# A change to a kernel

A Trainium2 kernel in raw Bass. Each change is traced through the code before it is run; then its result is given, and at the end why.

## The inputs

From the reference program:

~~~python
D_MODEL = 1024
BATCH = 1
SEQ = 256
DEPTH = 2
HEAD_DIM = 64
HEADS_A = 8
HEADS_B = 8
HEADS_C = 8
WIDTH = HEADS_A * HEAD_DIM
N_BRANCH = 3
ROPE_DIM = HEAD_DIM // 4
ROPE_THETA = 500000.0
MOBA_BLOCK = 256
MOBA_TOPK = 3
MOBA_Q_CHUNK = 32
IDX_HEADS = 8
IDX_DIM = 64
DSA_TOPK_MAX = 256
Q_BLOCK = 128
RMS_EPS = 1e-6
SECTION_SIZES = (
    WIDTH, WIDTH, WIDTH, WIDTH,
    WIDTH, WIDTH, WIDTH, WIDTH,
    WIDTH, WIDTH, WIDTH, WIDTH,
    IDX_HEADS * IDX_DIM, IDX_DIM, IDX_HEADS,
    HEADS_C,
    N_BRANCH * D_MODEL,
)
D_IN = sum(SECTION_SIZES)
SPLIT_POINTS = tuple(int(v) for v in np.cumsum(SECTION_SIZES)[:-1])
GRID_W = 64
CTX_LEN = 256
N_FOURIER_GROUPS = 4
FOURIER_GROUP_DIM = D_MODEL // 8
FOURIER_WIDTH = N_FOURIER_GROUPS * FOURIER_GROUP_DIM
N_SGU_HEADS = 4
SGU_HEAD_DIM = D_MODEL // 8
SGU_WIDTH = N_SGU_HEADS * SGU_HEAD_DIM
CHUNK = 128
EVEN_IN_WIDTH = FOURIER_WIDTH + 2 * SGU_WIDTH
EVEN_OUT_WIDTH = FOURIER_WIDTH + SGU_WIDTH
NA_HEADS = 16
def setup_inputs(seed=0):
    out = dict(first_inputs(seed))
    for name, value in second_inputs(seed + 1).items():
        if name != "x":
            out[name + "_2"] = value
    return out
def setup_inputs(seed=0):
    import zlib
    import numpy as np
    out = dict(_drawn_inputs(seed))
    spreads = {}
    factors = {'norm_gain': 3.842,
     'even_b_s_2': 3.418,
     'odd_q_g_2': 8.0,
     'odd_k_g_2': 8.0,
     'odd_rpb_2': 38.052,
     'ffn_conv_b_2': 8.0}
    for name, (base, spread) in spreads.items():
        noise = np.random.default_rng([zlib.crc32(name.encode()), seed]).standard_normal(out[name].shape)
        drawn = base * np.exp(spread * noise) if base else spread * noise
        out[name] = __import__('jax').numpy.asarray(drawn.astype(out[name].dtype))
    for name, factor in factors.items():
        out[name] = (out[name] * factor).astype(out[name].dtype)
    return out
~~~

## The kernel

This version passes the check below. Parts that the changes do not touch are left out, as marked.

~~~python
from contextlib import ExitStack
import numpy as np
import concourse.bass as bass
from concourse import mybir
F32 = mybir.dt.float32
F32R = mybir.dt.float32r
ALU = mybir.AluOpType
ACT = mybir.ActivationFunctionType
AX = mybir.AxisListType
P = 128
D = 1024
KC = D // P
SEQ = 256
CTX = 256
DEPTH = 2
HD = 64
WIDTH = 512
Q_IDX0 = 12 * WIDTH
K_IDX0 = Q_IDX0 + 512
W_IDX0 = K_IDX0 + HD
MERGE0 = W_IDX0 + 16
D_FF = 2816
FC = D_FF // P
EPS = 1e-6
SCALE = HD ** -0.5
NEG = -1.0e30
FILL = -3.0e38
TAKEN = -3.4e38
TOPK = 64
DMA_SCRATCH = 16 * 1024
SBUF_BYTES = 224 * 1024
SLOTS = 4
UNIT = 2048
BANKS = 3
ADA_COL = 256
SUM_COL = 352
ADA_UNITS = 24
AHEAD = 2
ROWS = {}
# ... lines 40 to 44 left out
VROWS = 384
assert _n <= VROWS
def constants():
    t = {}
# ... lines 49 to 70 left out
    c = np.outer(i, i).astype(np.float64) * (2 * np.pi / P)
    t["dft_c"] = np.concatenate([np.cos(c), np.sin(c)], 1).astype(np.float32)
    a = np.outer(np.arange(SEQ), np.arange(SEQ)).astype(np.float64) * (2 * np.pi / SEQ)
    s = 1.0 / np.sqrt(SEQ * P)
# ... lines 75 to 83 left out
    t["window"] = np.ascontiguousarray(np.tile(win, (2, 4))[:, ::-1])
    return t
class Steps:
    def __init__(self, known=None):
        self.known = known or {}
        self.names = {}
        self.count = {"start": 0, "layer": 0, "end": 0}
        self.part = "start"
        self.layer = 0
    def step(self, *names):
        self.count[self.part] += 1
        for name in names:
            self.names[(self.part, name)] = self.count[self.part]
        return 1
    def total(self, part):
        return self.known.get(part, 0)
    def value(self, part, n):
        per = self.total("layer")
        if part == "start":
            return per + n
        if part == "layer":
            if self.part == "layer":
                return self.layer * per + (per + self.total("start") + n)
            return per + self.total("start") + (DEPTH - 1) * per + n
        return per + self.total("start") + DEPTH * per + n
    def latest(self, *names):
        if self.part == "end":
            return max(self.at(x.lstrip("<"), before=x[0] == "<") for x in names)
        n = [self.known.get(("layer", x.lstrip("<")), 0) - (self.total("layer") if x[0] == "<" else 0) for x in names]
        return self.layer * self.total("layer") + (self.total("layer") + self.total("start") + max(n))
    def at(self, name, before=False):
        if before and self.part == "layer":
            return self.layer * self.total("layer") + (self.total("start") + self.known.get(("layer", name), 0))
        for part in (self.part, "layer", "start"):
            if (part, name) in self.known and not (before and part == "end"):
                return self.value(part, self.known[(part, name)])
        assert not self.known, name
        return 1
    def last(self):
        return self.value(self.part, self.count[self.part])
    def learned(self):
        return {**self.names, **self.count}
SETS = {"a": 0, "b": 1, "c": 0}
UNSCALED = ("qi", "qa", "ka", "va", "vb", "qb", "kb")
def layer_units():
    units = [("qi", 0), ("qi", 1)]
    for s in ("qa", "ka", "va", "vb", "qb", "kb", "ga", "gb", "qc", "kc", "vc", "gc"):
        units += [(s, i) for i in range(2)]
    for n in range(2):
        for half in range(2):
            units += [("gate", n * 4 + half * 2), ("gate", n * 4 + half * 2 + 1), ("branch", n * 2 + half)]
    units += [("gate", i) for i in range(8, 12)] + [("branch", 4), ("branch", 5)]
    units += [("out", i) for i in range(4)]
    return units
BATCHES = [(x, qt, hg) for x in "iabc" for qt in range(2) for hg in range(2)]
def layer_order():
    order, ada = [], [0]
    def ada_unit(n=1):
        for _ in range(n):
            order.append(("ada", ada[0]))
            if ada[0]:
                order.append(("ada turn", ada[0] - 1))
            ada[0] += 1
    for n, (kind, i) in enumerate(layer_units()):
        order.append(("unit", kind, i))
        if n % 2 == 0:
            ada_unit()
        if n == 47:
            order.append(("ada turn", ADA_UNITS - 1))
        if n == 0:
            order.append(("sumsq",))
        if n == 4:
            order.append(("h", 1))
        if n in (7, 8):
            order.append(("h low", n - 7))
        k = (n - 4) // 2
        if n >= 4 and n % 2 == 0:
            if 4 <= k - 1 < len(BATCHES) and BATCHES[k - 1][1]:
                order.append(("turn", k - 1, 1))
            if k < len(BATCHES):
                order.append(("scores", k))
        if n >= 5 and n % 2 == 1:
            if 4 <= k - 1 < len(BATCHES):
                order.append(("values", k - 1))
            if 4 <= k < len(BATCHES):
                order.append(("turn", k, 0))
        if n == 1:
            order += [("spread",), ("small",), ("rope", "qi")]
        if n == 2:
            order += [("h", 0), ("small turn",), ("rope", "ki")]
        if n == 3:
            order.append(("csum",))
        if n in (3, 5):
            order.append(("rope", {3: "qa", 5: "ka"}[n]))
        if n in (11, 13):
            order.append(("rope", {11: "qb", 13: "kb"}[n]))
        if 6 <= n <= 9:
            order.append(("topk", 0, n - 6))
        if 14 <= n <= 17:
            order.append(("topk", 1, n - 14))
        if n in (42, 43):
            order += [("merged", 2 * (n - 42)), ("merged", 2 * (n - 42) + 1)]
        if n >= 44:
            order.append(("x gain", n - 44))
            order.append(("squares", n - 44))
            order.append(("sums", n - 44))
    assert ada[0] == ADA_UNITS
    return order
ORDER = layer_order()
UNITS = [(kind, i) for what, *rest in ORDER if what == "unit" for kind, i in [rest]]
assert len(UNITS) % SLOTS == 0
JOBS = {}
for _what, *_rest in ORDER:
    if _what == "ada":
        JOBS[("ada", _rest[0], 0)] = len(JOBS)
    elif _what == "unit":
        for _j in range(2 if _rest[0] == "branch" else 1):
            JOBS[(*_rest, _j)] = len(JOBS)
assert len(JOBS) % BANKS == 0
JOB_AT = {n: job for job, n in JOBS.items()}
def end_order():
    order = [("final norm",), ("ctx",)]
    def all_squares(tag):
        order.extend(("squares", tag, c) for c in range(KC))
        order.extend(("sums", tag, c) for c in range(KC))
    def units(kind, n):
        for i in range(n):
            order.append(("unit", kind, i))
    def units_before_norm(kind, first, n, per, tag):
        for i in range(n):
            order.append(("unit", kind, first + i))
            order.extend((what, tag, per * i + c) for what in ("squares", "sums") for c in range(per))
        order.append(("mod norm", int(tag[0]), int(tag[1])))
    def ffn(layer):
        for grp in range(2):
            for j in range(FC // 2):
                order.append(("unit", f"up{layer}", grp * (FC // 2) + j))
            order.append(("flush", layer, grp))
            if layer == 0 and grp == 1:
                units_before_norm("down0", KC, KC, 1, "10")
            else:
                for m in range(KC):
                    order.append(("unit", f"down{layer}", grp * KC + m))
    all_squares("00")
    order.append(("mod norm", 0, 0))
    units("vs", 2)
    order.append(("sgu weights",))
    order.append(("unit", "f", 0))
    order.append(("v norm",))
    order.append(("unit", "f", 1))
    order.append(("dft feature", 0))
    order.append(("unit", "u", 0))
    order.append(("dft time", 0))
    order.append(("dft feature", 1))
    order.append(("unit", "u", 1))
    order.append(("sgu", 0))
    for g in range(1, 4):
        order.append(("dft time", g))
        if g < 3:
            order.append(("dft feature", g + 1))
        order.append(("sgu", g))
    units_before_norm("eo", 0, 4, 2, "01")
    ffn(0)
    units("nq", 4)
    between = {"nk1": [("qk squares", "q", 0), ("qk squares", "q", 1)], "nk2": [("qk sum", "q", 0), ("qk sum", "q", 1)],
               "nk3": [("qk spread", "q")], "nv0": [("qk squares", "k", 0)],
               "nv1": [("qk sum", "k", 0), ("qk squares", "k", 1)], "nv2": [("qk sum", "k", 1)],
               "nv3": [("qk spread", "k")]}
    for kind in ("nk", "nv"):
        for i in range(4):
            order.append(("unit", kind, i))
            order += between.get(f"{kind}{i}", [])
    for b in range(20):
        if b < 16:
            order.append(("near scores", b))
        if 2 <= b <= 17:
            order.append(("near turn", b - 2))
        if b >= 4:
            order.append(("near split", b - 4))
        if 3 <= b <= 18:
            order.append(("near values", b - 3))
        if b < 16:
            order.append(("near exp", b))
    units_before_norm("wo", 0, 4, 2, "11")
    ffn(1)
    order.append(("finish",))
    return order
END = end_order()
END_UNITS = [(kind, i) for what, *rest in END if what == "unit" for kind, i in [rest]]
def end_jobs(kind):
    return 1 if kind in ("nq", "wo", "up1", "down0", "down1") else 2
END_JOBS = {}
for _kind, _i in END_UNITS:
    for _j in range(end_jobs(_kind)):
        END_JOBS[(_kind, _i, _j)] = len(END_JOBS)
END_JOB_AT = {n: job for job, n in END_JOBS.items()}
def end_evacuator(kind, j):
    if kind in ("f", "u", "vs", "nq", "nk", "nv"):
        return "act"
    return "dve"
def evacuator(kind):
    return "dve" if kind in ("branch", "out", "ga", "gb", "gc") else "act"
def mod_col(part):
    return part * KC
def program(nc, ins, out, known):
    with ExitStack() as ctx:
        at = [DMA_SCRATCH]
        def sb(name, shape, dt=F32, offset=None):
            size = 4 * int(np.prod(shape[1:]))
            if offset is None:
                offset = at[0]
                at[0] += (size + 31) // 32 * 32
            return nc.alloc_sbuf_tensor_at(name, shape, dt, offset=offset)
        def bank(name, shape):
            return ctx.enter_context(nc.psum_tensor(name, shape, F32))
        def sem(name):
            return ctx.enter_context(nc.semaphore(name))
        raw = sb("raw", [P, SLOTS, UNIT])
        w_hi = sb("w_hi", [P, SLOTS, UNIT], F32R)
        w_lo = sb("w_lo", [P, SLOTS, UNIT], F32R, offset=DMA_SCRATCH)
        ada_raw = sb("ada_raw", [P, UNIT])
        ident = sb("ident", [P, P])
        ones = sb("ones", [P, P])
        vec = sb("vec", [P, VROWS])
        mod = sb("mod", [P, DEPTH, 48, 2])
        s_cols = sb("s_cols", [P, KC, 32])
        eps = sb("eps", [P, 1])
        eps_hd = sb("eps_hd", [P, 1])
        x_t = sb("x_t", [P, KC, SEQ])
        base = at[0]
        h_hi = sb("h_hi", [P, KC, SEQ], F32R)
        h_lo = sb("h_lo", [P, KC, SEQ], F32R)
        o_hi_at = at[0]
        o_hi = sb("o_hi", [P, 12, SEQ], F32R)
        rope_r = sb("rope_r", [P, 2, SEQ], offset=o_hi_at + 8192)
        rstd_b = sb("rstd_b", [P, SEQ], offset=o_hi_at + 10240)
        o_lo = sb("o_lo", [P, 12, SEQ], F32R)
        h = sb("h", [P, KC, SEQ])
        qk = [sb(f"qk{s}", [P, 8, SEQ]) for s in range(2)]
        v = [sb(f"v{s}", [P, 2, WIDTH]) for s in range(2)]
        g = [sb(f"g{s}", [P, 4, SEQ]) for s in range(2)]
        work = sb("work", [P, SEQ])
        ki = sb("ki", [P, SEQ])
        small_rows = work[0:80, :]
        token_root1 = sb("token_root1", [P, 2])
        turned = sb("turned", [P, 4, SEQ])
        scaled = sb("scaled", [P, 4, SEQ])
        probs_at = at[0]
        probs = [sb(f"probs{s}", [P, 4, SEQ]) for s in range(2)]
        probs_t = sb("probs_t", [P, 2, 4, P])
        gates = [t[:, :, :].rearrange("p (a b) t -> p a b t", a=2)[:, i, :, :] for t in (scaled, probs[0]) for i in range(2)]
        rope = sb("rope", [P, 2, SEQ])
        causal = sb("causal", [P, 2, SEQ])
        upto = sb("upto", [P, 2, SEQ])
        picked = sb("picked", [P, 2, SEQ])
        isc = sb("isc", [P, SEQ])
        csum_t = sb("csum_t", [P, SEQ])
        logf = sb("logf", [P, 2, P])
        small_at = at[0]
        w_small = sb("w_small", [P, KC, 80])
        w_small_lo = sb("w_small_lo", [P, KC, 80], F32R, offset=small_at)
        w_small_hi = sb("w_small_hi", [P, KC, 80], F32R)
        o_gated = sb("o_gated", [P, 2, 2, P])
        branch_y = turned[:, 0:2, :]
        pick = sb("pick", [P, 8])
        gain = sb("gain", [P, KC])
        gain_next = sb("gain_next", [P, KC])
        ada_bias = sb("ada_bias", [P, 48])
        mod_now = sb("mod_now", [P, 48, 2])
        ada_row = sb("ada_row", [P, 2, 256])
        add_parts = sb("add_parts", [P, 2])
        token_rstd1 = sb("token_rstd1", [P, 2])
        fbias = sb("fbias", [P, DEPTH, 8])
        fbias_now = sb("fbias_now", [P, 8])
        w_f = sb("w_f", [P, 2, 16])
        f_abs = sb("f_abs", [P, 2, 8])
        f_min = sb("f_min", [P, 2, 8])
        f_log = sb("f_log", [P, 2, 8])
        csum_q = sb("csum_q", [P, 2, 8])
        negmax = sb("negmax", [P, 2, 4])
        rowsum = sb("rowsum", [P, 2, 4])
        rowinv = sb("rowinv", [P, 4])
        top8 = sb("top8", [P, 8])
        s_f = sb("s_f", [P, 2, KC])
        used1 = at[0]
        at[0] = base
        c_t_at = at[0]
        c_t = sb("c_t", [P, KC, CTX])
        root_at = at[0]
        m_root = sb("m_root", [P, 512])
        m_rstd = sb("m_rstd", [P, 512])
        token_root = sb("token_root", [P, 4])
        token_rstd = sb("token_rstd", [P, 4])
        m_gain = sb("m_gain", [P, KC, 2])
        h2 = sb("h2", [P, KC, 512])
        h2_at = at[0] - 16384
        h2_hi_at = at[0]
        h2_hi = sb("h2_hi", [P, KC, 512], F32R)
        h2_lo = sb("h2_lo", [P, KC, 512], F32R)
        f_hi_at = at[0]
        f_hi = sb("f_hi", [P, FC // 2, 512], F32R)
        f_lo_at = at[0]
        f_lo = sb("f_lo", [P, FC // 2, 512], F32R)
        area = at[0]
        conv = sb("conv", [P, 2, 512])
        hidden = sb("hidden", [P, 2, 512])
        used2 = at[0]
        f_t = sb("f_t", [P, 4, 512], offset=h2_at)
        dft_f = [sb(f"dft_f{n}", [P, 4, 256], offset=h2_at + 8192 + 4096 * n) for n in range(2)]
        v_sq = sb("v_sq", [P, 4, 512], offset=f_lo_at + 8192)
        gated_b = sb("gated_b", [P, 2, 512], offset=root_at)
        u_t = sb("u_t", [P, 4, 512], offset=area)
        v_s = sb("v_s", [P, 4, 512], offset=area + 8192)
        v_sum = sb("v_sum", [P, 16], offset=area + 16384)
        v_inv = sb("v_inv", [P, 16], offset=area + 16448)
        tail = 8 * 2048
        dft_t = sb("dft_t", [P, 2, 2, SEQ], offset=f_hi_at + tail)
        w_s_t = sb("w_s_t", [P, 4, P], offset=f_hi_at + tail + 4096)
        w_s = sb("w_s", [P, 4, P], offset=f_lo_at + tail)
        b_s = sb("b_s", [1, 4, P], offset=f_lo_at + tail + 2048)
        dft_c = sb("dft_c", [P, 2 * P], offset=f_lo_at + tail + 4096)
        k_n = sb("k_n", [P, KC, 512], offset=h2_at)
        v_n = sb("v_n", [P, 4, D], offset=area)
        q_n = sb("q_n", [P, KC, SEQ], offset=f_hi_at + 8192)
        head_sum = sb("head_sum", [P, KC, 16], offset=f_hi_at + 16384)
        head_spread = sb("head_spread", [16, KC, P], offset=f_hi_at + 16896)
        qk_sq = sb("qk_sq", [P, 4, 512], offset=f_lo_at + 8192)
        window = sb("window", [P, SEQ], offset=f_lo_at + 16384)
        near_max = sb("near_max", [P, 2, 2], offset=f_lo_at + 18432)
        near_sum = sb("near_sum", [P, 2, 2], offset=f_lo_at + 18464)
        near_inv = sb("near_inv", [P, 4, 2], offset=f_lo_at + 18496)
        near_o = sb("near_o", [P, 2, P], offset=f_lo_at + 18560)
        near_ib = sb("near_ib", [P, 2, P], offset=f_lo_at + 19584)
        near_p = [sb(f"near_p{n}", [P, 2, 512], offset=h2_hi_at + 4096 * n) for n in range(3)]
        near_pt = sb("near_pt", [P, 2, 4, 2, P], offset=h2_hi_at + 12288)
        bias = [sb(f"bias{n}", [P, 4, SEQ], offset=c_t_at + 4096 * n if n < 2 else h2_hi_at + 20480)
                for n in range(3)]
        out_sb = sb("out_sb", [P, 2, D], offset=h2_at)
        c_in = sb("c_in", [P, 2, D], offset=probs_at)
        used2 = max(used2, area + 16384 + 256)
        assert used2 <= SBUF_BYTES, used2
        x_in = h[:, :, :].rearrange("p c t -> p (c t)").rearrange("p (t f) -> p t f", t=2)
        vec_in = qk[0][:, 0:2, :].rearrange("p a b -> p (a b)")[:, 0:VROWS].rearrange("p (a b) -> p a b", a=3)
        assert used1 <= SBUF_BYTES, used1
        banks_g = bank("banks_g", [P, BANKS, 512])
        bank_g = [banks_g[:, i, :] for i in range(BANKS)]
        bank_s = bank("bank_s", [P, 4, SEQ])
        bank_t = bank("bank_t", [P, 4, P])
        bank_o = bank("bank_o", [P, 512])
        bank_m = bank("bank_m", [P, 512])
        pe_steps, act_steps, dve_steps, pool_steps = (sem(f"{n}_steps") for n in ("pe", "act", "dve", "pool"))
        raw_loaded = [sem(f"raw_loaded{s}") for s in range(SLOTS)]
        ada_loaded = sem("ada_loaded")
        x_loaded = sem("x_loaded")
        consts_loaded = sem("consts_loaded")
        small_loaded = sem("small_loaded")
        stored = sem("stored")
        ctx_loaded = sem("ctx_loaded")
        end_loaded = sem("end_loaded")
        odd_loaded = sem("odd_loaded")
        bias_loaded = [sem(f"bias_loaded{n}") for n in range(3)]
        dve_start = sem("dve_start")
        x_gained, x_squared, first_lo = sem("x_gained"), sem("x_squared"), sem("first_lo")
        sp_passed, dve_passed, pe_passed = sem("sp_passed"), sem("dve_passed"), sem("pe_passed")
        pe_, act_, dve_, pool_ = (Steps(known.get(n)) for n in ("pe", "act", "dve", "pool"))
        every = (pe_, act_, dve_, pool_)
        def enter(part, layer=0):
            for s in every:
                s.part, s.layer = part, layer
        def loaded(u, layer):
            return layer * (16 * len(UNITS) // SLOTS) + 16 * (u // SLOTS + 1)
        def streams(kind_or_n):
            return 1 if kind_or_n in ("nq", "wo", "up1", "down1") else 2
        end_value, so_far = [], [16 * DEPTH * len(UNITS) // SLOTS] * SLOTS
        for u, (kind, i) in enumerate(END_UNITS):
            so_far[u % SLOTS] += 32 if kind in ("up0", "up1") else 16
            end_value.append(so_far[u % SLOTS])
        def size(kind):
            return FC // 2 * P if kind in ("down0", "down1") else UNIT
        x_streams = (x_t, c_t)
        def norm_tiles(tag):
            return 2 if tag in ("f", "11") else 4
        END_LOADS = 4
        def backwards(t):
            dims = [list(d) for d in t.ap]
            n = dims[-1][1]
            return bass.AP(t.tensor, t.offset + n - 1, dims[:-1] + [[-1, n]])
        def conv_col(ly, tap, i):
            n = ROWS["conv_b"] + ly * FC + i if tap == 3 else ROWS["conv_w"] + (ly * 3 + tap) * FC + i
            return vec[:, n:n + 1]
        def near_banks(b):
            return bank_s[:, :, :].rearrange("p (e a) k -> p e (a k)", e=2) if b % 2 == 0 else banks_g[:, 1:3, :]
        block = ctx.enter_context(nc.Block())
        CONSTS = 6
        @block.sync
        def _(sp):
            enter("start")
            sp.dma_start(ident[:, :], ins["ident"]).then_inc(x_loaded, 16)
            sp.dma_start(vec_in, ins["vectors"].rearrange("(a p) f -> p a f", p=P)).then_inc(x_loaded, 16)
            sp.dma_start(x_in, ins["x"][0].rearrange("(t p) f -> p t f", p=P)).then_inc(x_loaded, 16)
            with sp.Fori(0, DEPTH) as layer:
                enter("layer", layer)
                w_in_l = ins["w_in"][bass.ds(layer, 1)].rearrange("l (c p) n -> (l p) c n", p=P)
                def columns(c0, n):
                    return w_in_l[:, :, c0:c0 + n]
                for u, (kind, i) in enumerate(UNITS):
                    before = (u - SLOTS) % len(UNITS)
                    sp.wait_ge(pe_steps, pe_.at(f"unit{before}", before=u < SLOTS))
                    sp.sem_inc(sp_passed, 1)
                    slot = raw[:, u % SLOTS, :]
                    if kind == "branch":
                        n, half = divmod(i, 2)
                        src = ins["w_branch"][bass.ds(layer, 1), n].rearrange("l (c p) n -> (l p) c n", p=P)[
                            :, :, half * 512:half * 512 + 512]
                        dst = slot.rearrange("p (c n) -> p c n", c=4)
                    else:
                        dst = slot.rearrange("p (c n) -> p c n", c=KC)
                        if kind == "out":
                            src = ins["w_out"][bass.ds(layer, 1)].rearrange("l (c p) n -> (l p) c n", p=P)[
                                :, :, i * 256:i * 256 + 256]
                        elif kind == "gate":
                            src = columns(MERGE0 + i * 256, 256)
                        elif kind == "qi":
                            src = columns(Q_IDX0 + i * 256, 256)
                        else:
                            section = "abc".index(kind[1]) * 4 + "qkvg".index(kind[0])
                            src = columns(section * WIDTH + i * 256, 256)
                    sp.dma_start(dst, src).then_inc(raw_loaded[u % SLOTS], 16)
                    if u == 1:
                        sp.wait_ge(pe_steps, pe_.at("small", before=True))
                        sp.dma_start(w_small[:, :, :], columns(K_IDX0, 80)).then_inc(small_loaded, 16)
                    if u and u % 2 == 0 or u == len(UNITS) - 1:
                        n = u // 2 if u % 2 else u // 2 - 1
                        sp.wait_ge(pe_steps, pe_.at(f"ada{(n - 1) % ADA_UNITS}", before=n == 0))
                        sp.sem_inc(sp_passed, 1)
                        sp.dma_start(ada_raw[:, :].rearrange("p (c n) -> p c n", c=KC),
                                     ins["ada_w"][bass.ds(layer, 1)].rearrange("l (c p) n -> (l p) c n", p=P)[
                                         :, :, n * 256:n * 256 + 256]).then_inc(ada_loaded, 16)
            enter("end")
            sp.wait_ge(pe_steps, pe_.at("values15"))
            sp.dma_start(c_in[:, :, :], ins["ctx"][0].rearrange("(t p) f -> p t f", p=P)).then_inc(ctx_loaded, 16)
            for u, (kind, i) in enumerate(END_UNITS):
                if u >= SLOTS:
                    sp.wait_ge(pe_steps, pe_.at(f"unit{u - SLOTS}"))
                else:
                    sp.wait_ge(pe_steps, pe_.at(f"unit{len(UNITS) + u - SLOTS}", before=True))
                slot = raw[:, u % SLOTS, :]
                cols = slice(i * 256, i * 256 + 256)
                if kind in ("up0", "up1"):
                    src = ins["w_up"][int(kind[2])].rearrange("(c p) (g n) -> p c g n", p=P, g=2)
                    for gv in range(2):
                        sp.dma_start(slot.rearrange("p (c g n) -> p c g n", c=KC, g=2)[:, :, gv, :],
                                     src[:, :, gv, i * P:i * P + P]).then_inc(raw_loaded[u % SLOTS], 16)
                    continue
                if kind in ("down0", "down1"):
                    grp, m = divmod(i, KC)
                    rows = slice(grp * (D_FF // 2), (grp + 1) * (D_FF // 2))
                    src = ins["w_down"][int(kind[4]), rows, m * P:m * P + P].rearrange("(c p) n -> p c n", p=P)
                    dst = slot[:, 0:FC // 2 * P].rearrange("p (c n) -> p c n", c=FC // 2)
                else:
                    dst = slot.rearrange("p (c n) -> p c n", c=KC)
                    name, c0 = {"f": ("even_in", 0), "u": ("even_in", 512), "vs": ("even_in", 1024),
                                "eo": ("even_out", 0), "nq": ("qkv", 0), "nk": ("qkv", D), "nv": ("qkv", 2 * D),
                                "wo": ("odd_out", 0)}[kind]
                    src = ins[name].rearrange("(c p) n -> p c n", p=P)[:, :, c0 + i * 256:c0 + i * 256 + 256]
                sp.dma_start(dst, src).then_inc(raw_loaded[u % SLOTS], 16)
            sp.wait_ge(act_steps, act_.at("out1"))
            sp.dma_start(out.rearrange("o (t p) f -> p (o t) f", p=P), out_sb[:, :, :]).then_inc(stored, 16)
            sp.wait_ge(stored, 16)
        @block.tensor
        def _(pe):
            enter("start")
            pe.sem_inc(pe_steps, pe_.total("layer") or 1)
            pe.wait_ge(x_loaded, 16 * 3)
            for a in range(3):
                last = nc.tensor.transpose(bank_t[:, a, :], vec_in[:, a, :], ident[:, :])
            last.then_inc(pe_steps, pe_.step("vec turned"))
            for b in range(4):
                for j in range(2):
                    for t in range(2):
                        dst = [bank_s[:, 0:2, :], bank_s[:, 2:4, :], bank_o[:, :].rearrange("p (j t) -> p j t", j=2),
                               bank_m[:, :].rearrange("p (j t) -> p j t", j=2)][b][:, j, t * P:t * P + P]
                        last = nc.tensor.transpose(dst, x_in[:, t, (2 * b + j) * P:(2 * b + j + 1) * P], ident[:, :])
                last.then_inc(pe_steps, pe_.step(f"x turned{b}"))
            def sum_squares(layer=None):
                pe.wait_ge(x_squared, layer * 3 + 3 if pe_.part == "layer" else DEPTH * 3 + 3)
                for t in range(2):
                    for j in range(2):
                        last = nc.tensor.matmul(bank_m[:, SUM_COL + t:SUM_COL + t + 1],
                                                qk[0][:, j, t * P:t * P + P], ones[:, 0:1],
                                                start=j == 0, stop=j == 1)
                last.then_inc(pe_steps, pe_.step("sumsq"))
            with pe.Fori(0, DEPTH) as layer:
                enter("layer", layer)
                u = 0
                bank_m_read = []
                for what, *arg in ORDER:
                    if what == "unit":
                        kind, i = arg
                        s = u % SLOTS
                        need = [f"lo{u}"] if u >= AHEAD else []
                        if u < AHEAD:
                            pe.wait_ge(first_lo, layer * AHEAD + (u + 1))
                        kcs = 4 if kind == "branch" else KC
                        wh = w_hi[:, s, :].rearrange("p (c n) -> p c n", c=kcs)
                        wl = w_lo[:, s, :].rearrange("p (c n) -> p c n", c=kcs)
                        hh, hl = (o_hi, o_lo) if kind in UNSCALED else (h_hi, h_lo)
                        if kind == "ga" and i == 0:
                            need.append("h lo1")
                        if kind == "branch" and i % 2 == 0:
                            need.append(f"o lo{7 + 4 * (i // 2)}")
                        for j in range(2 if kind == "branch" else 1):
                            k = JOBS[(kind, i, j)]
                            gb = bank_g[k % BANKS]
                            b3 = (k - BANKS) % len(JOBS)
                            who = evacuator(JOB_AT[b3][0])
                            if who == "dve":
                                need.append(("<" if k < BANKS else "") + f"empty{b3}")
                            else:
                                pe.wait_ge(act_steps, act_.at(f"empty{b3}", before=k < BANKS))
                            if need:
# ... lines 605 to 771 left out
            def lanes(t):
                return t[:, :].rearrange("p (a b) -> p a b", a=4)
            u = 0
            for what, *arg in END:
# ... lines 776 to 803 left out
                    def bank_empty(k):
                        if k < BANKS:
                            n = len(JOBS) - BANKS + k
                            if evacuator(JOB_AT[n][0]) == "dve":
                                pe.wait_ge(dve_steps, dve_.at(f"empty{n}", before=True))
                            else:
                                pe.wait_ge(act_steps, act_.at(f"empty{n}", before=True))
                        elif end_evacuator(*END_JOB_AT[k - BANKS][::2]) == "dve":
                            pe.wait_ge(dve_steps, dve_.at(f"empty{k - BANKS}"))
                        else:
                            pe.wait_ge(act_steps, act_.at(f"empty{k - BANKS}"))
# ... lines 815 to 878 left out
                elif what in ("final norm", "mod norm"):
# ... lines 880 to 891 left out
                    for t in range(norm_tiles(tag)):
                        dst = bank_m[:, t * P:t * P + P] if tag == "f" else bank_t[:, t, :]
                        last = nc.tensor.matmul(dst, token_rstd[:, t:t + 1].to_broadcast([P, P]),
                                                ident[:, :], start=True, stop=True)
                    last.then_inc(pe_steps, pe_.step(f"spread{tag}"))
                elif what == "sgu weights":
                    pe.wait_ge(end_loaded, 16 * END_LOADS)
                    pe.wait_ge(act_steps, act_.at("ctx3"))
                    for g_ in range(4):
                        last = nc.tensor.transpose(bank_t[:, g_, :], w_s[:, g_, :], ident[:, :])
                    last.then_inc(pe_steps, pe_.step("sgu weights"))
                elif what == "dft feature":
                    g_, = arg
                    pe.wait_ge(act_steps, act_.at("dft feature" + str(g_ - 1) if g_ else f"empty{END_JOBS[('f', 1, 1)]}"))
                    for t in range(4):
                        last = nc.tensor.matmul(bank_s[:, t, :], f_t[:, g_, t * P:t * P + P], dft_c[:, :],
                                                start=True, stop=True)
                    last.then_inc(pe_steps, pe_.step(f"dft feature{g_}"))
# ... lines 910 to 924 left out
                elif what == "sgu":
                    g_, = arg
                    pe.wait_ge(dve_steps, dve_.at(f"gated b{g_ - 1}" if g_ else "v norm"))
                    pe.wait_ge(act_steps, act_.at("ctx3"))
                    nc.tensor.matmul(bank_o[:, :], ones[0:1, :], b_s[0:1, g_:g_ + 1, :].to_broadcast([1, 4, P]),
                                     start=True, stop=False)
                    for t in range(4):
# ... lines 932 to 1009 left out
        def _(act):
# ... lines 1011 to 1022 left out
            def squares(i):
                nc.scalar.activation(qk[0][:, 2 * i:2 * i + 2, :], x_t[:, 2 * i:2 * i + 2, :], ACT.Square
                                     ).then_inc(act_steps, act_.step(f"squares{i}"))
# ... lines 1026 to 1052 left out
                def high(u):
                    if u < AHEAD:
                        act.wait_ge(raw_loaded[u % SLOTS], loaded(u, layer + 1))
                    else:
                        act.wait_ge(raw_loaded[u % SLOTS], loaded(u, layer))
                    act.wait_ge(pe_steps, pe_.at(f"unit{(u - SLOTS) % len(UNITS)}", before=AHEAD <= u < SLOTS))
                    nc.scalar.activation(w_hi[:, u % SLOTS, :], raw[:, u % SLOTS, :], ACT.Copy
                                         ).then_inc(act_steps, act_.step(f"hi{u}"))
# ... lines 1061 to 1200 left out
            def high(u):
                n = size(END_UNITS[u][0])
                act.wait_ge(raw_loaded[u % SLOTS], end_value[u])
                act.wait_ge(pe_steps, pe_.at(f"unit{len(UNITS) - SLOTS + u if u < SLOTS else u - SLOTS}",
                                             before=u < SLOTS))
                nc.scalar.activation(w_hi[:, u % SLOTS, 0:n], raw[:, u % SLOTS, 0:n], ACT.Copy
                                     ).then_inc(act_steps, act_.step(f"hi{u}"))
            act.wait_ge(pe_steps, pe_.at("sumsq"))
            act.dma_start(dft_c[:, :], ins["dft_c"]).then_inc(end_loaded, 16)
            act.dma_start(dft_t[:, :, :, :], ins["dft_t"]).then_inc(end_loaded, 16)
            act.dma_start(w_s[:, :, :], ins["w_s"].rearrange("g p q -> p g q")).then_inc(end_loaded, 16)
            act.dma_start(b_s[0:1, :, :], ins["b_s"].rearrange("(o g) p -> o g p", o=1)).then_inc(end_loaded, 16)
            def load_bias(n):
                qt, h4 = divmod(n, 4)
                for r in range(2):
                    src = bass.AP(ins["rpb"].tensor, ((2 * qt + r) * 16 + 4 * h4) * 4 * 31, [[1, 64], [31, 16], [1, 64]])
                    act.dma_start(bias[n % 3][64 * r:64 * r + 64, :, :].rearrange("p h (i k) -> p (h i) k", i=4),
                                  src).then_inc(bias_loaded[n % 3], 16)
            def silu(ly, i):
                act.wait_ge(dve_steps, dve_.at(f"conv{ly} {i}"))
                n = SEQ * streams(f"up{ly}")
                nc.scalar.activation(conv[:, i % 2, 0:n], conv[:, i % 2, 0:n], ACT.Silu
                                     ).then_inc(act_steps, act_.step(f"silu{ly} {i}"))
            def hidden_high(ly, i):
                act.wait_ge(dve_steps, dve_.at(f"hidden{ly} {i}"))
                if i == FC // 2:
                    act.wait_ge(pe_steps, pe_.at(f"job{END_JOBS[(f'down{ly}', KC - 1, 0)]}"))
                n = SEQ * streams(f"up{ly}")
                nc.scalar.activation(f_hi[:, i % (FC // 2), 0:n], hidden[:, i % 2, 0:n], ACT.Copy
                                     ).then_inc(act_steps, act_.step(f"f hi{ly} {i}"))
            u = 0
            for what, *arg in END:
# ... lines 1233 to 1309 left out
                elif what in ("final norm", "mod norm"):
# ... lines 1311 to 1313 left out
                    act.wait_ge(pe_steps, pe_.at("sumsq" if tag == "f" else f"sumsq{tag}"))
                    nc.scalar.activation(token_root[:, 0:tiles], bank_m[:, col:col + tiles], ACT.Sqrt, scale=1.0 / D,
                                         bias=eps[:, 0:1]).then_inc(act_steps, act_.step(f"root{tag}"))
                    if tag == "f":
                        continue
                    ly, w = arg
                    for c in range(KC):
# ... lines 1321 to 1329 left out
                        for s_ in range(tiles // 2):
                            t = slice(s_ * SEQ, s_ * SEQ + SEQ)
                            nc.scalar.activation(h2[:, c, t], h2[:, c, t], ACT.Identity,
                                                 scale=m_gain[:, c, s_:s_ + 1],
                                                 bias=mod[:, ly, mod_col(3 * w) + c, s_:s_ + 1]
                                                 ).then_inc(act_steps, act_.step(f"h2{tag} {c}"))
# ... lines 1336 to 1478 left out
        def _(dve):
# ... lines 1480 to 1483 left out
            def add_squares(i, n):
                if i > 1:
                    dve.wait_ge(x_squared, n)
                to = qk[0][:, 0:2, :]
                nc.vector.tensor_tensor(to, to, qk[0][:, 2 * i:2 * i + 2, :], ALU.add).then_inc(x_squared, 1)
            def x_low(c, gains):
                dve.wait_ge(act_steps, act_.at(f"x hi{c}"))
                nc.vector.scalar_tensor_tensor(o_lo[:, c, :], x_t[:, c, :], gains[:, c:c + 1],
                                               o_hi[:, c, :].bitcast(F32), ALU.mult, ALU.subtract
                                               ).then_inc(x_gained, 1)
            def first_low(u):
                dve.wait_ge(act_steps, act_.at(f"hi{u}"))
                nc.vector.tensor_tensor(w_lo[:, u % SLOTS, :], raw[:, u % SLOTS, :],
                                        w_hi[:, u % SLOTS, :].bitcast(F32), ALU.subtract).then_inc(first_lo, 1)
# ... lines 1498 to 1520 left out
                def low(u):
                    dve.wait_ge(act_steps, act_.at(f"hi{u}"))
                    nc.vector.tensor_tensor(w_lo[:, u % SLOTS, :], raw[:, u % SLOTS, :],
                                            w_hi[:, u % SLOTS, :].bitcast(F32), ALU.subtract
                                            ).then_inc(dve_steps, dve_.step(f"lo{u}"))
# ... lines 1526 to 1534 left out
                def normalize(k):
                    nk = P * (BATCHES[k][1] + 1)
                    dve.wait_ge(act_steps, act_.at(f"exp{k}"))
                    own()
                    nc.vector.reciprocal(rowinv[:, :], rowsum[:, k % 2, :]).then_inc(dve_steps, dve_.step("rowinv"))
                    own()
                    pb = probs[k % 2][:, :, 0:nk]
                    nc.vector.tensor_tensor(pb, pb, rowinv[:, :].rearrange("p (s o) -> p s o", o=1).to_broadcast(
                        [P, 4, nk]), ALU.mult).then_inc(dve_steps, dve_.step(f"probs{k}"))
# ... lines 1544 to 1759 left out
            def low(u):
                n = size(END_UNITS[u][0])
                dve.wait_ge(act_steps, act_.at(f"hi{u}"))
                nc.vector.tensor_tensor(w_lo[:, u % SLOTS, 0:n], raw[:, u % SLOTS, 0:n],
                                        w_hi[:, u % SLOTS, 0:n].bitcast(F32), ALU.subtract
                                        ).then_inc(dve_steps, dve_.step(f"lo{u}"))
            def multiply(ly, i):
                n = SEQ * streams(f"up{ly}")
                job = END_JOBS[(f"up{ly}", i, 1 if ly == 0 else 0)]
                vb = bank_g[job % BANKS][:, 0:512] if ly == 0 else bank_g[job % BANKS][:, SEQ:2 * SEQ]
                dve.wait_ge(act_steps, act_.at(f"silu{ly} {i}"))
                dve.wait_ge(pe_steps, pe_.at(f"job{job}"))
                own()
                nc.vector.tensor_tensor(hidden[:, i % 2, 0:n], conv[:, i % 2, 0:n], vb, ALU.mult).then_inc(
                    dve_steps, dve_.step(f"hidden{ly} {i}", f"empty{job}"))
            def hidden_low(ly, i):
                n = SEQ * streams(f"up{ly}")
                dve.wait_ge(act_steps, act_.at(f"f hi{ly} {i}"))
                nc.vector.tensor_tensor(f_lo[:, i % (FC // 2), 0:n], hidden[:, i % 2, 0:n],
                                        f_hi[:, i % (FC // 2), 0:n].bitcast(F32), ALU.subtract
                                        ).then_inc(dve_steps, dve_.step(f"f lo{ly} {i}"))
            def near_reciprocal(b):
                dve.wait_ge(act_steps, act_.at(f"near exp{b}"))
                nc.vector.reciprocal(near_inv[:, b % 4, :], near_sum[:, b % 2, :]).then_inc(
                    dve_steps, dve_.step(f"near inv{b}"))
            u = 0
            for what, *arg in END:
# ... lines 1787 to 1835 left out
                elif what == "sums":
                    tag, c = arg
                    ly, w = int(tag[0]), int(tag[1])
                    if c == 0:
                        col = ROWS["norm1" if w == 0 else "norm2"] + ly * KC
                        own()
                        nc.vector.scalar_tensor_tensor(
                            m_gain[:, :, :], mod[:, ly, mod_col(3 * w + 1):mod_col(3 * w + 1) + KC, :], 1.0,
                            vec[:, col:col + KC].rearrange("p (c o) -> p c o", o=1).to_broadcast([P, KC, 2]),
                            ALU.add, ALU.mult).then_inc(dve_steps, dve_.step("m gain"))
# ... lines 1846 to 1851 left out
                elif what in ("final norm", "mod norm"):
                    tag = "f" if what == "final norm" else f"{arg[0]}{arg[1]}"
                    tiles = norm_tiles(tag)
                    dve.wait_ge(act_steps, act_.at(f"root{tag}"))
                    nc.vector.reciprocal(token_rstd[:, 0:tiles], token_root[:, 0:tiles]).then_inc(
                        dve_steps, dve_.step(f"token rstd{tag}"))
                    if tag == "f":
# ... lines 1859 to 1958 left out
def vectors(inputs):
    parts = [inputs["norm_gain"], inputs["final_gain"], inputs["norm1_g_2"], inputs["norm2_g_2"],
             inputs["ffn_conv_w_2"], inputs["ffn_conv_b_2"], inputs["c_2"], inputs["c_ctx_2"],
             inputs["odd_q_g_2"], inputs["odd_q_g_2"], inputs["odd_k_g_2"], inputs["odd_k_g_2"],
             np.zeros(6 * P, np.float32), inputs["ada_b_2"]]
    flat = np.concatenate([np.asarray(a).reshape(-1) for a in parts])
    return np.concatenate([flat, np.zeros(VROWS * P - flat.size, np.float32)]).reshape(VROWS, P)
def kernel(**inputs):
    import concourse.bacc as bacc
    from concourse.bass_utils import run_bass_kernel_spmd as run
    arrays = {name: np.ascontiguousarray(inputs[key]) for name, key in (
        ("x", "x"), ("w_in", "w_in"), ("w_branch", "w_branch"), ("w_out", "w_out"), ("forget_bias", "forget_bias"),
        ("ada_w", "ada_w_2"), ("ctx", "ctx_2"), ("w_up", "ffn_w_up_2"), ("w_down", "ffn_w_down_2"))}
    for name, key in (("even_in", "even_w_in_2"), ("even_out", "even_w_out_2"), ("w_s", "even_w_s_2"),
                      ("b_s", "even_b_s_2"), ("qkv", "odd_w_qkv_2"), ("odd_out", "odd_w_o_2")):
        arrays[name] = np.ascontiguousarray(inputs[key][0])
    rpb = np.asarray(inputs["odd_rpb_2"])[0, :, ::-1, ::-1]
# ... lines 1976 to 1979 left out
    def build(known):
        nc = bacc.Bacc("TRN2", target_bir_lowering=False, num_devices=1)
        ins = {n: nc.dram_tensor(n, a.shape, mybir.dt.from_np(a.dtype), kind="ExternalInput").ap()
               for n, a in arrays.items()}
        out = nc.dram_tensor("out", (1, SEQ, D), F32, kind="ExternalOutput").ap()
        return nc, program(nc, ins, out, known)
    nc, known = build({})
    nc, again = build(known)
    assert known == again
    r = run(nc, [arrays], core_ids=[0])
    return r.results[0]["out"]
~~~

## The check

Each version is built for the chip and then run in the instruction-level simulator with its race detector on. The run must end, and the outputs must be finite and agree with the reference within bounds. A version can fail by a data race, a semaphore race, a deadlock, NaN or inf, wrong values, a read of memory that it has not written, or a refusal by the build. The simulator fills memory that was never written with NaN and refuses most reads of bytes that still belong to an earlier tile.

## Change 1, to the kernel above

~~~diff
--- before.py
+++ after.py
@@ -310,7 +310,11 @@
         eps = sb("eps", [P, 1])
         eps_hd = sb("eps_hd", [P, 1])
         x_t = sb("x_t", [P, KC, SEQ])
+        token_root = sb("token_root", [P, 4])
+        token_rstd = sb("token_rstd", [P, 4])
+        m_gain = sb("m_gain", [P, KC, 2])
         base = at[0]
+        assert base % 512 == 448
         h_hi = sb("h_hi", [P, KC, SEQ], F32R)
         h_lo = sb("h_lo", [P, KC, SEQ], F32R)
         o_hi_at = at[0]
@@ -372,12 +376,10 @@
         root_at = at[0]
         m_root = sb("m_root", [P, 512])
         m_rstd = sb("m_rstd", [P, 512])
-        token_root = sb("token_root", [P, 4])
-        token_rstd = sb("token_rstd", [P, 4])
-        m_gain = sb("m_gain", [P, KC, 2])
         h2 = sb("h2", [P, KC, 512])
         h2_at = at[0] - 16384
         h2_hi_at = at[0]
+        assert h2_hi_at % 512 == 448
         h2_hi = sb("h2_hi", [P, KC, 512], F32R)
         h2_lo = sb("h2_lo", [P, KC, 512], F32R)
         f_hi_at = at[0]
@@ -399,9 +401,9 @@
         tail = 8 * 2048
         dft_t = sb("dft_t", [P, 2, 2, SEQ], offset=f_hi_at + tail)
         w_s_t = sb("w_s_t", [P, 4, P], offset=f_hi_at + tail + 4096)
-        w_s = sb("w_s", [P, 4, P], offset=f_lo_at + tail)
-        b_s = sb("b_s", [1, 4, P], offset=f_lo_at + tail + 2048)
-        dft_c = sb("dft_c", [P, 2 * P], offset=f_lo_at + tail + 4096)
+        w_s = sb("w_s", [P, 4, P], offset=f_lo_at + tail + P)
+        b_s = sb("b_s", [1, 4, P], offset=f_lo_at + tail + 2048 + P)
+        dft_c = sb("dft_c", [P, 2 * P], offset=f_lo_at + tail + 4096 + P)
         k_n = sb("k_n", [P, KC, 512], offset=h2_at)
         v_n = sb("v_n", [P, 4, D], offset=area)
         q_n = sb("q_n", [P, KC, SEQ], offset=f_hi_at + 8192)
~~~

### Trace

1. Hunks in order.
 - `token_root`, `token_rstd` and `m_gain` are allocated before `base`, with `assert base % 512 == 448`.
 - Their three old lines in the second layout go, and `assert h2_hi_at % 512 == 448` comes.
 - `w_s`, `b_s` and `dft_c` move up by `P`, 128 bytes.
 - No instruction, wait, semaphore, shape or bank changes.

2. Does the first assert hold? From 16384: `raw` ends at 49152, `w_hi` 81920, `ada_raw` 90112, `ident` 90624, `ones` 91136, `vec` 92672, `mod` 93440, `s_cols` 94464, the two eps tiles 94528, `x_t` 102720. The moved tiles add 32 + 32 + 64 = 128, so `base` = 102848 = 200·512 + 448. It holds.

3. Second assert: `c_t` 8192, `m_root` 2048, `m_rstd` 2048 and `h2` 16384 sum to 28672 = 56·512. `h2_hi_at` = 131520, remainder 448. Before, it was 102720 + 28672 + 128 = 131520 as well. So `h2`, `h2_hi`, `f_hi`, `f_lo` and `area` keep their addresses, while every layer tile, `c_t`, `m_root` and `m_rstd` rise by 128.

4. Is there space for the first layout? `o_hi_at` = 119232, `o_lo` 131520, `h` 143808, `qk` 152000 to 168384, `v` to 176576, `g` to 184768, `work` and `ki` to 186816, `token_root1` to 186848, `turned` 190944, `scaled` 195040, `probs` 203232, `probs_t` 207328, `rope` 209376, causal/upto/picked 215520, `isc`, `csum_t`, `logf` 218592, both w_small tiles 223712, `o_gated` 225760, pick and the gains 225856, `ada_bias` 226048, `mod_now` 226432, `ada_row` 228480, the two 32-byte tiles 228544, `fbias` pair 228640, `w_f` 228768, three f tiles 228960, `csum_q` 229024, negmax/rowsum/rowinv/top8 229152, `s_f` 229216. The limit is 229376, so 160 bytes remain. `used2` stays at 209344 + 16640 = 225984.

5. Does the `c_in` load meet the early constants? `c_in` is at `probs_at`: 195040 to 203232. `w_s` unshifted would begin at 186816 + 16384 = 203200, inside it. Shifted, `w_s` is 203328 to 205376, `b_s` to 207424, `dft_c` to 208448. The three are disjoint and inside `f_lo`, which ends at 209344. The 128 bytes close this one.

6. Are the early constant loads ordered with the layer's readers? ACT issues them after `act.wait_ge(pe_steps, pe_.at("sumsq"))`. `w_s` starts 96 bytes into `probs_t` and `dft_c` 96 bytes into `rope`, exactly the old relation, since both sides moved by 128. `dft_t` stays at 180672 to 184768, now exactly `g[1]`; formerly it covered `g[1]` from byte 128 plus the head of `work`. Section b's gating ends long before the last sumsq, as the order places its batches before the last units.

7. Which end tiles meet different layer tiles?
 - `h2` (115136 to 131520) ends exactly with `o_hi`, and its head takes 128 more bytes of `h_lo`, whose unit matmuls precede sumsq on the in-order PE queue.
 - `h2_hi` starts exactly at `o_lo`; `x_low` writes there in the last layer, and chunk 0 of `o_lo` was already shared with `h2` and `h2_hi`. The end writes follow the final norm chain through DVE.
 - `w_s_t` at 184768 covers `work` and `ki`, both already covered in most bytes before.
 - `u_t` at 209344 gains the last 32 bytes of `rope`; `v_s` at 217536 gains the last 32 of `csum_t`. Both were last read during the layer.

8. `v_sum` (225728) and `v_inv` (225792 to 225856) now cover the tail of `o_gated`, then `pick`, `gain` and `gain_next`. Could an end reader of `gain` lose its data? Formerly these sat at 225632 to 225728, inside `v_s`, which is written even earlier in the same phase, so nothing later could have depended on them. No new clobber.

9. `gated_b` spans `root_at` 111040 to 115136 and stops exactly at `h2_at`. Previously it ended just below `token_root`. `bias[0]` and `bias[1]` follow `c_t_at` and fill exactly `c_t`. `v_sq` ends at 203200, below `w_s`. `near_ib` ends at 207424; `window` and it reuse `w_s` and `b_s` bytes after the FFN has overwritten them anyway.

10. Are the moved tiles written before being read? `token_root` by the Sqrt activation, then reciprocal under `act_.at(f"root{tag}")`; `m_gain` by DVE at `c == 0`. Their new bytes have no alias, so for these three tiles the move only removes hazards. Starts are 32-byte multiples, above the 4-byte element alignment the Trainium skill's SBUF page asks for.

11. Parts of the end phase and of `constants` and `kernel` are left out; names there resolve to the same tiles. The riskiest access is the `w_s` DMA beside `c_in`, closed by `offset=f_lo_at + tail + P`. The forecast is a pass.

Verdict before the run: it passes the check (chance of passing: 93 in 100).

### Result

The version passed the check. It also gave the right result on a Trainium2 chip.

## Why change 1 passed

A near version failed with a data race:

~~~text
RaceCondition: Single-core race (core 0)
READ(c_in_160) without proper synchronization with prior op WRITE(w_s_137) that updates end_loaded to 48, but this READ only waited on end_loaded >= 0. The prior op is SDMA packets on HWDGE queue of Activation (qActDynamicHW) engines 0,1,2,3,4,5,6,7,8,9,10,11,12,13,14,15 (#8 on engine 0).
Prior Instruction I-11215 : ACT DMACopy out=[dt.float32@w_s_137_set:[[512, 128], [128, 4], [1, 128]]] in=[dt.float32@w_s_set:[[128, 128], [16384, 4], [1, 128]]] queue=qActDynamicHW mode=Copy oob_is_err=True cce_op=AluOpType.bypass single_packet=False ant_dge_precooked=True  update:S[end_loaded]+=16
[cut]
~~~

From that version to this one:

~~~diff
--- before.py
+++ after.py
@@ -402,7 +402,7 @@
         dft_t = sb("dft_t", [P, 2, 2, SEQ], offset=f_hi_at + tail)
         w_s_t = sb("w_s_t", [P, 4, P], offset=f_hi_at + tail + 4096)
-        w_s = sb("w_s", [P, 4, P], offset=f_lo_at + tail)
-        b_s = sb("b_s", [1, 4, P], offset=f_lo_at + tail + 2048)
-        dft_c = sb("dft_c", [P, 2 * P], offset=f_lo_at + tail + 4096)
+        w_s = sb("w_s", [P, 4, P], offset=f_lo_at + tail + P)
+        b_s = sb("b_s", [1, 4, P], offset=f_lo_at + tail + 2048 + P)
+        dft_c = sb("dft_c", [P, 2 * P], offset=f_lo_at + tail + 4096 + P)
         k_n = sb("k_n", [P, KC, 512], offset=h2_at)
         v_n = sb("v_n", [P, 4, D], offset=area)
~~~

The riskiest point is the 128-byte rise of the layer tiles. `c_in`, at `probs_at`, moves to bytes 195040 to 203232. `w_s` hangs on `f_lo_at` = 186816, which the change leaves in place. At the old offset, `f_lo_at + tail` = 203200, the last 32 bytes of `c_in` are the first 32 of `w_s`.

Nothing printed orders those two. ACT issues the `w_s` load after `act.wait_ge(pe_steps, pe_.at("sumsq"))`, while SP loads `c_in` after its wait on `values15`. The near version's message names exactly this pair: `READ(c_in_160)` against `WRITE(w_s_137)`, the reader having waited only on `end_loaded >= 0`. The reader is likely the PE transposes of the context; those lines are left out.

`offset=f_lo_at + tail + P` puts `w_s` at 203328, which is 96 bytes clear of `c_in`. `b_s` at 205376 and `dft_c` at 207424 move along, so the three stay disjoint and end at 208448, inside `f_lo`. Before the change `c_in` ended at 203104, so the same 96-byte gap protected the passing kernel.

The deciding rule is from the message and the code: bytes written by a DMA and read by another engine need an order between the two, such as a wait of the reader on that DMA's semaphore or, where the read comes first, a wait for that read before the DMA is issued, or must be disjoint.

The trace in hindsight. The forecast was right. Step 5 decided it: it found the 32-byte overlap that an unshifted `w_s` would have and closed it with the new offset, the pair that the near run reports. Recounting gives the same addresses, including 160 bytes left in the first layout. Steps 6 and 7 rested partly on left-out lines, for when the layer tiles are last used and how the final norm chain orders the end writes; the pass and the chip result show no fault there.

To carry over. When tiles of one overlaid SBUF layout shift and tiles of the other stay, recompute in bytes every pair that is live together without a wait between them, above all DMA targets loaded early; a gap of 96 bytes does not survive a shift of 128.
